# A change to a kernel

A Trainium2 kernel in raw Bass. Each change is traced through the code before it is run; then its result is given, and at the end why.

## The inputs

From the reference program:

~~~python
D_MODEL = 1024
BATCH = 1
SEQ = 256
DEPTH = 2
DEC_BATCH = 8
DEC_SEQ = 8
PAST_LEN = 1024
PAGE_SIZE = 128
F32 = jnp.float32
RMS_EPS = 1e-6
CONV_WIDTH = 4
SSD_HEADS = 8
SSD_HEAD_DIM = 64
SSD_INNER = SSD_HEADS * SSD_HEAD_DIM
SSD_GROUPS = 2
SSD_STATE = 64
SSD_CONV_DIM = SSD_INNER + 2 * SSD_GROUPS * SSD_STATE
SSD_CHUNK = 64
HG_HEADS = 4
HG_KEY = 128
HG_VAL = 128
HG_INNER = HG_HEADS * HG_VAL
HG_CHUNK = 16
MLA_HEADS = 8
MLA_Q_LORA = 256
MLA_KV_LORA = 256
MLA_NOPE = 64
MLA_ROPE = 32
MLA_V = 64
MLA_INNER = MLA_HEADS * MLA_V
ROPE_THETA = 10000.0
Q_BLOCK = 128
LRU_WIDTH = 512
LRU_BLOCKS = 8
LRU_BLOCK_DIM = LRU_WIDTH // LRU_BLOCKS
LRU_C = 8.0
N_BRANCH = 4
BRANCH_WIDTH = 512
IN_SIZES = (SSD_INNER, SSD_CONV_DIM, SSD_HEADS,
            HG_HEADS * HG_KEY, HG_HEADS * HG_KEY, HG_INNER, HG_INNER,
            MLA_Q_LORA, MLA_KV_LORA, MLA_ROPE,
            LRU_WIDTH, LRU_WIDTH,
            N_BRANCH * D_MODEL)
D_IN = sum(IN_SIZES)
MOE_GROUPS = 4
~~~

The reference program's inputs, by name, type and shape:

~~~text
x_prompt: float32 [1, 256, 1024]
x_sample: float32 [8, 8, 1024]
c_prompt: float32 [1, 1024]
c_sample: float32 [8, 1024]
cache_kv_latent: float32 [2, 80, 128, 256]
cache_k_rope: float32 [2, 80, 128, 32]
state_ssm: float32 [2, 8, 8, 64, 64]
state_ssm_conv: float32 [2, 8, 3, 768]
state_hgrn: float32 [2, 8, 4, 128, 128]
state_lru: float32 [2, 8, 512]
state_lru_conv: float32 [2, 8, 3, 512]
page_table: int32 [8, 8]
norm1_g: float32 [2, 1024]
norm2_g: float32 [2, 1024]
w_mod: float32 [2, 1024, 6144]
b_mod: float32 [2, 6144]
w_in: float32 [2, 1024, 9000]
ssd_conv_w: float32 [2, 4, 768]
ssd_conv_b: float32 [2, 768]
ssd_dt_bias: float32 [2, 8]
ssd_a_log: float32 [2, 8]
ssd_d: float32 [2, 8]
ssd_norm_g: float32 [2, 512]
hg_lb_raw: float32 [2, 512]
hg_norm_g: float32 [2, 128]
mla_q_norm_g: float32 [2, 256]
mla_w_uq: float32 [2, 256, 768]
mla_kv_norm_g: float32 [2, 256]
mla_w_ukv: float32 [2, 256, 1024]
lru_conv_w: float32 [2, 4, 512]
lru_conv_b: float32 [2, 512]
lru_w_r: float32 [2, 8, 64, 64]
lru_b_r: float32 [2, 512]
lru_w_i: float32 [2, 8, 64, 64]
lru_b_i: float32 [2, 512]
lru_a: float32 [2, 512]
w_branch: float32 [2, 4, 512, 1024]
w_out: float32 [2, 1024, 1024]
moe_w_grp: float32 [2, 1024, 4]
moe_b_grp: float32 [2, 4]
moe_w_rt: float32 [2, 1024, 32]
moe_b_rt: float32 [2, 32]
moe_w_gate: float32 [2, 32, 1024, 256]
moe_w_up: float32 [2, 32, 1024, 256]
moe_w_down: float32 [2, 32, 256, 1024]
final_norm_g: float32 [1024]
~~~

## The kernel

This version passes the check below. Parts that the changes do not touch are left out, as marked.

~~~python
from contextlib import ExitStack
import concourse.bass as bass
import numpy as np
from concourse import mybir
ALU = mybir.AluOpType
ACT = mybir.ActivationFunctionType
AX = mybir.AxisListType
F32 = mybir.dt.float32
I32 = mybir.dt.int32
U32 = mybir.dt.uint32
P = 128
DEPTH, D, SEQ, NB, TS = 2, 1024, 256, 8, 8
NSAMP = NB * TS
T = SEQ + NSAMP
KD = D // P
NREQ = 1 + NB
# ... lines 17 to 20 left out
NH, HD, NST = 8, 64, 64
# ... lines 22 to 24 left out
NEXP, HID = 32, 256
# ... lines 26 to 28 left out
BIG = 1e30
# ... lines 30 to 32 left out
NDENSE = 40
# ... lines 34 to 39 left out
        self.sem, self.n = sem, 0
    def link(self, eng, ins):
        self.n += 1
        ins.then_inc(self.sem, 1)
        eng.wait_ge(self.sem, self.n)
# ... lines 45 to 55 left out
    return K.nc.scalar.activation(out, total, ACT.Sqrt, bias=K.eps[:, 0:1], scale=1.0 / n)
# ... lines 57 to 62 left out
        mm = pe.matmul(K.ps[32 * q:32 * q + NREQ, bank, :], silu_c, panel[:, q * 512:(q + 1) * 512], start=first, stop=last)
# ... lines 64 to 68 left out
        ins = K.nc.vector.tensor_copy(dst[32 * q:32 * q + NREQ, part, :], K.ps[32 * q:32 * q + NREQ, bank, :])
# ... lines 70 to 72 left out
        ins = K.nc.scalar.copy(dst[32 * q:32 * q + NREQ, 0, :], K.ps[32 * q:32 * q + NREQ, bank, :])
# ... lines 74 to 76 left out
        mm = pe.transpose(K.ps[:, bank, m * P:(m + 1) * P], rows[:, part, m * P:(m + 1) * P], K.ident[:, :])
# ... lines 78 to 85 left out
    return K.nc.vector.scalar_tensor_tensor(out=K.gain[:, n], in0=K.mod[:, 24 * n + 8:24 * n + 16, :], scalar=1.0,
                                            in1=K.cols[:, c:c + 8].unsqueeze(2).to_broadcast([P, 8, NREQ]),
                                            op0=ALU.add, op1=ALU.mult)
def load_in_panel(K, sp, l, n, j, win):
    sp.dma_start(win[:, j], K.d["w_in"][l, n].rearrange("o p k n -> p (o k) n")).then_inc(K.sem(f"in_loaded{j}"), 16)
class Filler:
# ... lines 92 to 94 left out
        self.K, self.l, self.win, self.done, self.copied, self.loaded = K, l, win, 0, 0, IN_SLOTS
# ... lines 96 to 108 left out
    def products(self, pe, count):
        K = self.K
        for _ in range(min(count, self.TILES * KD - self.done)):
            i, k = self.done // KD, self.done % KD
            j = (self.FIRST + i) % IN_SLOTS
            if k == 0:
                pe.wait_ge(K.lsem(f"fl_loaded{j}"), 16 * (i // IN_SLOTS + 1))
                if i >= 2:
                    pe.wait_ge(K.lsem(f"fl_copied{i % 2}"), i // 2)
            mm = pe.matmul(K.ps[:, self.BANKS[i % 2], 0:T], self.win[:, j, k, :], K.h[:, k, :], start=(k == 0), stop=(k == KD - 1))
            if k == KD - 1:
                mm.then_inc(K.lsem("fl_done"), 1)
            self.done += 1
    def copy(self, act, count=1):
        K = self.K
        for _ in range(count):
            i = self.copied
            act.wait_ge(K.lsem("fl_done"), i + 1)
            K.nc.scalar.copy(K.proj[:, self.FIRST + i, :], K.ps[:, self.BANKS[i % 2], 0:T]).then_inc(K.lsem(f"fl_copied{i % 2}"), 1)
            self.copied += 1
# ... lines 129 to 134 left out
def sum_over_partitions(K, pe, out, tiles, start=True):
    for n, tile in enumerate(tiles):
        mm = pe.matmul(out, K.ones[:, :], tile, start=(n == 0), stop=(n == len(tiles) - 1))
# ... lines 138 to 144 left out
def normalise_on_vector(K, dve, link, n, tag, rstd):
    v, s = K.nc.vector, K.sem
    def scale(i):
        v.tensor_tensor(K.h[:, 2 * i:2 * i + 2, :], K.x[:, 2 * i:2 * i + 2, :],
                        rstd.unsqueeze(1).to_broadcast([P, 2, T]), ALU.mult).then_inc(s(tag + "_scaled"), 1)
# ... lines 150 to 211 left out
def projection_stage(K, l, G, win, wmod, F):
# ... lines 213 to 215 left out
    rows, wsm = spare_panel(wmod), wmod[:, 2, 0:KD * (ROPE + NH)].rearrange("p (k c) -> p k c", k=KD)
    dtt = wmod[0:NH, 2, 1024:1024 + 3 * T].rearrange("p (q t) -> p q t", q=3)
    with (K.tile("conv_in", [P, 10, NB, 3], F32) as cin, K.tile("conv_out", [P, 10, NREQ, 3], F32) as cout,
# ... lines 219 to 221 left out
        t = work[:, :].rearrange("p (n h t) -> p n h t", n=3, h=4)
        rstd = work[:, 0:T]
        @block.sync
        def _(sp):
# ... lines 226 to 232 stand in the diff
                load_in_panel(K, sp, l, slice(n, n + 1), n % IN_SLOTS, win)
                k = (n - 3) // IN_SLOTS
                if n == IN_SLOTS * k + 3 and 1 <= k < KD:
                    sp.wait_ge(s("late_used"), k)
                    load_late_mod(K, sp, l, slice(k, k + 1), wmod)
            h0T, h0 = ssd_states(K)
            sp.dma_start(h0T, K.d["ssm_T"][l]).then_inc(s("h0T_loaded"), 16)
            sp.dma_start(h0, K.d["ssm_P"][l]).then_inc(s("h0_loaded"), 16)
            F.load_first(sp)
        @block.tensor
        def _(pe):
# ... lines 244 to 251 left out
            for n in range(NDENSE):
# ... lines 253 to 277 left out
        def _(dve):
# ... lines 279 to 288 left out
            v.tensor_copy(K.dt[:, :], K.ps[ROPE:ROPE + NH, SMALL, 0:T]).then_inc(s("dt_copied"), 1)
# ... lines 290 to 303 left out
        def _(act):
# ... lines 305 to 310 left out
            def evacuate(n0, n1):
                for n in range(n0, n1):
                    act.wait_ge(s("in_tile_done"), n + 1)
                    a.copy(K.proj[:, n, :], K.ps[:, n % BANKS, 0:T]).then_inc(s("in_evacuated"), 1)
# ... lines 315 to 326 left out
            a.activation(dtt[:, 1, :], dtt[:, 0, :], ACT.Exp).then_inc(s("wend_exp"), 1)
# ... lines 328 to 335 left out
def conv_on_vector(K, dve, link, xx, cin, cout):
# ... lines 337 to 346 left out
    v.tensor_copy(cout[:, :, 1:NREQ, :], seg[:, :, :, TS:SEG])
# ... lines 348 to 359 left out
def dt_on_scalar(K, act, link, dtt):
    a, s = K.nc.scalar, K.sem
    act.wait_ge(s("dt_copied"), 1)
    link(a.activation(dtt[:, 0, :], K.dt[:, :], ACT.Identity, bias=K.cols[0:NH, C_DTB:C_DTB + 1]))
    link(a.activation(dtt[:, 1, :], dtt[:, 0, :], ACT.Abs))
    link(a.activation(K.acol[:, :], K.cols[0:NH, C_ALOG:C_ALOG + 1], ACT.Exp))
    link(a.activation(dtt[:, 1, :], dtt[:, 1, :], ACT.Exp, scale=-1.0))
    a.activation(dtt[:, 2, :], dtt[:, 1, :], ACT.Ln, bias=1.0).then_inc(s("dt_ready"), 1)
def dt_on_vector(K, dve, link, dtt):
    v, s = K.nc.vector, K.sem
# ... lines 370 to 378 stand in the diff
    v.tensor_tensor(K.wend[:, :], dtt[:, 1, :], K.dt[:, :], ALU.mult)
def hgrn_gates_on_scalar(K, act, link, G, t, lb):
    a, s, x = K.nc.scalar, K.sem, K.proj[:, HF0:HF0 + 4, :]
    act.wait_ge(s("lb_diff"), 1)
# ... lines 383 to 393 left out
def hgrn_gates_on_vector(K, dve, link, G, t, lb):
    v, s, x = K.nc.vector, K.sem, K.proj[:, HF0:HF0 + 4, :]
    bc = lambda c: c.unsqueeze(2).to_broadcast([P, 4, T])
    v.tensor_tensor(lb[:, 3, :], K.cols[:, C_HG1:C_HG1 + 4], K.cols[:, C_HG0:C_HG0 + 4], ALU.subtract
# ... lines 398 to 414 left out
    link(v.tensor_tensor(t[:, 1], t[:, 1], t[:, 0], ALU.subtract))
    link(v.tensor_tensor(t[:, 1], t[:, 1], t[:, 2], ALU.add))
    for h in range(4):
        v.tensor_tensor_scan(G.b[:, h, :], K.keep[:, :], t[:, 1, h, :], 0.0, ALU.mult, ALU.add)
# ... lines 419 to 422 left out
def ssd_stage(K, l, F):
    nc, s = K.nc, K.sem
    REG = ((0, P, 0, SEQ, 0), (P, P, P, P, SEQ), (SEQ, NSAMP, SEQ, NSAMP, SEQ + P))
    SC = SEQ + P + NSAMP
    ACS_BANKS = (4, 5, 0)
    with ExitStack() as e:
# ... lines 429 to 441 stand in the diff
        block = e.enter_context(nc.Block(no_gpsimd_drain=True))
        XB, BB, CB = K.proj[:, XBC0:XBC0 + 4], K.proj[:, XBC0 + 4], K.proj[:, XBC0 + 5]
        @block.sync
        def _(sp):
            F.load(sp, 7)
            sp.wait_ge(s("ssm_out_ready"), 1)
            sp.dma_start(K.d["o_ssm"][l], hout[:, :, :, :]).then_inc(s("ssm_stored"), 16)
            F.load(sp, 2)
            sp.wait_ge(s("ssm_stored"), 16)
        @block.tensor
        def _(pe):
            for r, (s0, n, _, _, _) in enumerate(REG):
# ... lines 454 to 460 stand in the diff
            for g in range(2):
                for s0, n, t0, m, c0 in REG:
                    mm = pe.matmul(K.ps[0:n, 4 + g, c0:c0 + m], BB[64 * g:64 * g + 64, s0:s0 + n],
# ... lines 464 to 473 stand in the diff
            pe.wait_ge(s("ssd_c_pad"), 1)
            for n in range(2):
                for j in range(4):
                    for g in range(2):
                        half = slice(64 * g, 64 * g + 64)
                        mm = pe.matmul(K.ps[32 * j:32 * j + 32, g, n * 256:(n + 1) * 256], c_pad[half, 4 * n + j, :],
# ... lines 480 to 506 stand in the diff
                for r in range(2):
                    mm = pe.matmul(K.ps[:, 3, q * NST:(q + 1) * NST], xw[:, r, q * P:(q + 1) * P],
                                   bT[:, r, 64 * g:64 * g + 64], start=(r == 0), stop=(r == 1))
            mm.then_inc(s("ssd_state_p"), 1)
            for q in range(4):
                g = q // 2
# ... lines 513 to 520 stand in the diff
        @block.vector
        def _(dve):
            v, link = nc.vector, lambda ins: K.vc.link(dve, ins)
            link(v.memset(c_pad, 0.0))
            v.tensor_copy(c_pad[:, :, 0:TS], CB[:, SEQ:T].rearrange("p (b t) -> p b t", t=TS)).then_inc(s("ssd_c_pad"), 1)
            v.memset(cbm[:, :, :], 0.0)
            v.memset(E[:, :, :], 0.0)
# ... lines 528 to 532 left out
            v.tensor_copy(bT[:, 0:2, :].rearrange("p r n -> p (r n)"), K.ps[:, 3, 0:2 * P])
            v.tensor_copy(bT[0:NSAMP, 2, :], K.ps[0:NSAMP, 3, 2 * P:3 * P])
            v.tensor_copy(rT[:, 0:2].rearrange("p r q h -> p (r q h)"), K.ps[:, 3, 3 * P:3 * P + 6 * NH])
            link(v.tensor_copy(rT[0:NSAMP, 2].rearrange("p q h -> p (q h)"), K.ps[0:NSAMP, 3, 3 * P + 6 * NH:3 * P + 9 * NH]))
            dve.sem_inc(s("ssd_tm_read"), 1)
            for out, q in ((xdt, 1), (xw, 2)):
                for r in range(3):
                    ins = v.tensor_tensor(out[:, r].rearrange("p (h d) -> p h d", h=NH),
                                          xT[:, r].rearrange("p (h d) -> p h d", h=NH),
                                          rT[:, r, q, :].unsqueeze(2).to_broadcast([P, NH, HD]), ALU.mult)
# ... lines 543 to 550 stand in the diff
                v.tensor_tensor(cbm[:, g, 0:SEQ + P], K.ps[:, 4 + g, 0:SEQ + P], K.causal[:, 0:SEQ + P], ALU.mult)
                link(v.tensor_tensor(cbm[0:NSAMP, g, SEQ + P:SC], K.ps[0:NSAMP, 4 + g, SEQ + P:SC],
                                     K.causal[0:NSAMP, SEQ + P:SC], ALU.mult))
# ... lines 554 to 567 stand in the diff
                link(v.tensor_tensor(K.proj[:, Z0 + q, SEQ:T], K.proj[:, Z0 + q, SEQ:T], yi[:, q, :], ALU.add))
# ... lines 569 to 575 stand in the diff
                    ins = v.tensor_scalar(E[0:n, h % 2, c0:c0 + m], K.ps[0:n, ACS_BANKS[h % 3], t0:t0 + m], rT[0:n, r, 0, h:h + 1],
                                          0.0, ALU.subtract, ALU.min)
                ins.then_inc(s("ssd_seg"), 1)
                if h >= 1:
# ... lines 580 to 588 stand in the diff
            dve.wait_ge(s("h0_loaded"), 16)
            dve.wait_ge(s("ssd_state_p"), 1)
            link(v.tensor_copy(hout[:, :, 0, :], K.ps[:, 3, 0:4 * NST].rearrange("p (q n) -> p q n", q=4)))
            for q in range(4):
# ... lines 593 to 600 stand in the diff
            for q in range(4):
                v.scalar_tensor_tensor(out=K.proj[:, Z0 + q, :], in0=K.proj[:, Z0 + q, :],
                                       scalar=K.cols[:, C_SSDN + q:C_SSDN + q + 1], in1=rstd,
                                       op0=ALU.mult, op1=ALU.mult)
            dve.wait_ge(s("ssd_state_used"), 4)
            dve.sem_inc(s("ssm_out_ready"), 1)
# ... lines 607 to 612 stand in the diff
            act.wait_ge(s("ssd_carried"), 1)
            for g in range(2):
                a.copy(carried[:, g].rearrange("p n c -> p (n c)"), K.ps[:, g, :]).then_inc(s("ssd_carried_copied"), 1)
            F.copy(act, 3)
            for h in range(NH):
                act.wait_ge(s("ssd_seg"), h + 1)
                a.activation(E[:, h % 2, :], E[:, h % 2, :], ACT.Exp).then_inc(s("ssd_E"), 1)
                if h in (3, 5, 7):
                    F.copy(act)
# ... lines 622 to 635 stand in the diff
    TILES = ((0, P), (P, P), (SEQ, NSAMP))
    with (K.tile("u_hg_D", [P, 3, 4, T], F32) as Dk, K.tile("hg_mask", [P, len(HG_LEVELS) - 1, T], I32) as mask,
          nc.Block(no_gpsimd_drain=True) as block):
        q = K.proj[:, HQ0:HQ0 + 4, :]
# ... lines 640 to 644 left out
        def halves(ap, L):
# ... lines 646 to 649 left out
            if L <= TS:
                return w[:, :, 0:L // 2], w[:, :, L // 2:L], w[:, :, L // 2 - 1:L // 2].to_broadcast([P, 4 * T // L, L // 2])
            return (w[:, :, :, 0:L // 2], w[:, :, :, L // 2:L],
                    w[:, :, :, L // 2 - 1:L // 2].to_broadcast([P, 4, SEQ // L, L // 2]))
# ... lines 654 to 664 left out
        def _(dve):
            v, link = nc.vector, lambda ins: K.vc.link(dve, ins)
            link(v.memset(G.A[:, :, SEQ:T], 0.0))
            def decays(n):
                L = HG_LEVELS[n]
# ... lines 670 to 672 left out
                v.tensor_tensor(d2, b2, ref, ALU.subtract).then_inc(s("hg_seg"), 1)
            def weights(n):
                L = HG_LEVELS[n]
# ... lines 676 to 711 left out
        def _(act):
            for n, L in enumerate(HG_LEVELS):
# ... lines 714 to 716 left out
                if n >= 1:
                    F.copy(act, 2 if n == 1 else n % 2)
        @block.tensor
        def _(pe):
            for h in range(4):
                for r, (t0, n) in enumerate(TILES):
                    mm = pe.matmul(gram(3, h, r), G.k[:, h, t0:t0 + n], q[:, h, t0:t0 + n], start=True, stop=True)
            mm.then_inc(s("hg_gram"), 1)
            F.products(pe, 16)
            for n, L in enumerate(HG_LEVELS):
                F.products(pe, 3)
# ... lines 728 to 731 left out
                for h in range(4):
# ... lines 733 to 735 left out
                    for r, (t0, w) in enumerate(TILES[:3 if L <= TS else 2]):
                        mm = pe.matmul(gram(3 * (n % 2), h, r), W[:, h, t0:t0 + w], W[:, h, t0:t0 + w],
                                       start=True, stop=True)
                mm.then_inc(s("hg_gram"), 1)
def hgrn_output_stage(K, l, G, F):
    nc, s = K.nc, K.sem
    REG = ((0, P), (P, P), (SEQ, NSAMP))
    with ExitStack() as e:
        sb = lambda n, sh: e.enter_context(K.tile("t_" + n, sh, F32))
# ... lines 745 to 751 stand in the diff
        O = K.proj[:, HQ0:HQ0 + 4, :]
        @block.sync
        def _(sp):
            for h in range(4):
                if h >= 2:
                    sp.wait_ge(s("hg_state_ready"), h - 1)
                sp.dma_start(s0[:, h % 2], K.d["hgrn"][l, h]).then_inc(s(f"hg_s0_loaded{h % 2}"), 16)
# ... lines 759 to 768 left out
        def _(dve):
# ... lines 770 to 780 left out
            v.tensor_tensor(prompt(kw), G.b[:, :, SEQ - 1:SEQ].to_broadcast([P, 4, SEQ]), prompt(G.b), ALU.subtract)
            v.tensor_tensor(sample(kw), bS[:, :, :, TS - 1:TS].to_broadcast([P, 4, NB, TS]), bS, ALU.subtract
# ... lines 783 to 786 left out
            for n, (dst, sig) in enumerate(((vT, "hg_vT"), (kwT, "hg_kwT"))):
                dve.wait_ge(s("hg_tm"), n + 1)
                v.tensor_copy(dst[:, 0:2].rearrange("p r h c -> p r (h c)"), K.ps[:, 0 + 3 * n:2 + 3 * n, :])
                v.tensor_copy(dst[0:NSAMP, 2].rearrange("p h c -> p (h c)"), K.ps[0:NSAMP, 2 + 3 * n, :]).then_inc(s(sig), 1)
            dve.wait_ge(s("hg_vT"), 1)
# ... lines 792 to 799 stand in the diff
                link(v.tensor_tensor(sout[:, h % 2, 1:NREQ], s0[:, h % 2], be[:, h].unsqueeze(2).to_broadcast([P, NB, P]), ALU.mult))
                dve.wait_ge(s("hg_o"), h + 1)
                B = 2 * (h % 2)
                v.tensor_copy(O[:, h, :], K.ps[:, B, 0:T]).then_inc(s("hg_o_copied"), 1)
                dve.wait_ge(s("hg_state"), h + 1)
                v.tensor_copy(sout[:, h % 2, 0], K.ps[:, B + 1, 2 * P:3 * P])
                so = sout[:, h % 2, 1:NREQ].rearrange("p (a b) n -> p a (b n)", a=2)
                v.tensor_tensor(so, so, K.ps[:, 4:6, :], ALU.add).then_inc(s("hg_state_ready"), 1)
# ... lines 808 to 811 left out
        def _(act):
# ... lines 813 to 821 left out
            F.copy(act, 2)
            for h in range(4):
                act.wait_ge(s("hg_carried"), h + 1)
                a.copy(carried[:, h % 2].rearrange("p n c -> p (n c)"), K.ps[:, 2 * (h % 2) + 1, 0:2 * P]
                       ).then_inc(s("hg_carried_copied"), 1)
                if h >= 2:
                    F.copy(act)
# ... lines 829 to 835 left out
        def _(pe):
# ... lines 837 to 846 left out
            F.products(pe, 8)
# ... lines 848 to 853 left out
            for h in range(4):
                B = 2 * (h % 2)
                F.products(pe, 4)
# ... lines 857 to 860 left out
                for b in range(NB):
                    r0, c0 = 32 * (b % 4), P * (b // 4)
                    mm = pe.matmul(K.ps[r0:r0 + 32, B + 1, c0:c0 + P], q_pad[:, h, b, :], s0[:, h % 2, b], start=True, stop=True)
                mm.then_inc(s("hg_carried"), 1)
                o = K.ps[:, B, :]
                pe.matmul(o[:, 0:P], vT[:, 0, h], G.A[:, h, 0:P], start=True, stop=True)
                pe.matmul(o[:, P:SEQ], vT[:, 0, h], G.A01[:, h], start=True, stop=False)
                pe.matmul(o[:, P:SEQ], vT[:, 1, h], G.A[:, h, P:SEQ], start=False, stop=True)
                pe.matmul(o[:, SEQ:T], vT[0:NSAMP, 2, h], G.A[0:NSAMP, h, SEQ:T], start=True, stop=False)
                pe.wait_ge(s("hg_carried_copied"), h + 1)
                for n in range(2):
                    mm = pe.matmul(o[:, SEQ + n * 32:SEQ + (n + 1) * 32], carried[:, h % 2, n], K.row_select[:, :],
                                   start=False, stop=(n == 1))
                mm.then_inc(s("hg_o"), 1)
                pe.matmul(K.ps[:, B + 1, 2 * P:3 * P], kwT[:, 0, h], vT[:, 0, h], start=True, stop=False)
                pe.matmul(K.ps[:, B + 1, 2 * P:3 * P], kwT[:, 1, h], vT[:, 1, h], start=False, stop=True)
                pe.wait_ge(s("hg_vm"), h + 1)
# ... lines 878 to 885 stand in the diff
            F.products(pe, 8)
            sum_of_squares(3)
            F.products(pe, 8)
LN_FLOOR = 1e-18
LOG_LN_FLOOR = -41.44653167389282
def lru_gates_on_scalar(K, act, link, U):
# ... lines 892 to 895 left out
    for n in range(8):
        dst, c0, c = (U.r, C_BR, n) if n < 4 else (U.i, C_BI, n - 4)
        act.wait_ge(s("lru_gates"), n + 1)
        a.activation(dst[:, c], K.ps[:, 3 + n % 2, 0:T], ACT.Sigmoid, bias=K.cols[:, c0 + c:c0 + c + 1]
# ... lines 900 to 911 left out
def lru_log_decay(K, dve, link, U):
# ... lines 913 to 918 left out
    v.tensor_tensor(U.r, U.r, U.soft[:, 3].unsqueeze(2).to_broadcast([P, 4, T]), ALU.mult).then_inc(s("lru_loga"), 1)
# ... lines 920 to 940 left out
def lru_scan(K, dve, link, U):
    v, s = K.nc.vector, K.sem
    row = lambda ap: ap.rearrange("p c t -> p (c t)")
    link(v.tensor_tensor_scan(row(U.X), row(U.r), row(U.t[:, :, :]), 0.0, ALU.mult, ALU.add))
    v.tensor_copy(U.out[:, :, 0:1], U.X[:, :, SEQ - 1:SEQ])
    v.tensor_copy(U.out[:, :, 1:NREQ], sample(U.X)[:, :, :, TS - 1]).then_inc(s("lru_out_ready"), 1)
# ... lines 947 to 950 left out
def mla_project_stage(K, l, A, F):
    nc, s = K.nc, K.sem
    with ExitStack() as e:
        sb = lambda n, sh: e.enter_context(K.tile("t_" + n, sh, F32))
# ... lines 955 to 957 left out
        U = Core()
        U.w, U.t = sb("lru_w", [P, 2, 4, P]), sb("lru_t", [P, 4, T])
        U.soft, U.h0, U.out = sb("lru_soft", [P, 4, 4]), sb("lru_h0", [P, 4, NB]), sb("lru_out", [P, 4, NREQ])
# ... lines 961 to 1025 left out
        def _(act):
            a, link = nc.scalar, lambda ins: K.ac.link(act, ins)
            act.dma_start(U.w[:, :, :, :], K.d["lru_w"][l]).then_inc(s("lru_w_loaded"), 16)
            act.dma_start(U.h0[:, :, :], K.d["lru_state"][l]).then_inc(s("lru_h0_loaded"), 16)
            act.wait_ge(s("mla_ss"), 1)
            root_of_mean(K, rstd[:, :, :], K.ps[:, 0:2, 0:T], 256).then_inc(s("mla_root"), 1)
            def copy_absorbed(heads):
                for h in heads:
                    act.wait_ge(s("q_abs_done"), h + 1)
                    a.copy(A.qa[:, :, h, :], K.ps[:, 2 + 2 * (h % 2):4 + 2 * (h % 2), 0:T]).then_inc(s("q_abs_copied"), 1)
# ... lines 1036 to 1097 left out
def mla_prompt_stage(K, l, A, F):
# ... lines 1099 to 1102 left out
    with K.tile("pr_stat", [P, 4, 4, 4], F32) as st, nc.Block(no_gpsimd_drain=True) as block:
# ... lines 1104 to 1180 left out
        def _(dve):
            v, link = nc.vector, lambda ins: K.vc.link(dve, ins)
            def less_maximum(n, g):
                q = 2 * n + g
                dve.wait_ge(s("pr_scores"), q + 1)
                own = scores(n, g, n)
# ... lines 1187 to 1240 left out
def page_numbers(K, eng, n, columns=slice(0, NPAGE)):
# ... lines 1242 to 1252 left out
def mla_sample_stage(K, l, A, F):
    nc, s = K.nc, K.sem
    NK, PAIRS, HALF = PAST + NSAMP, NB // 2, NPAGE // 2
    PER_HALF = 16 * 2 * HALF
    SCORES, OWN, OUT, TURNED = (1, 0), 2, 3, (4, 5)
    with ExitStack() as e:
        sb = lambda n, sh: e.enter_context(K.tile("t_" + n, sh, F32))
# ... lines 1260 to 1268 left out
        rows = lambda r: slice(r * NSAMP, (r + 1) * NSAMP)
# ... lines 1270 to 1283 left out
        def _(pe):
            def query(b, c):
                return qa_b[:, c, b] if c < 2 else qr_b[0][:, b]
            def score_own(n):
                for c in range(3):
                    own = K.proj[:, KVD0 + c, SEQ:T] if c < 2 else K.krope[:, SEQ:T]
# ... lines 1290 to 1347 left out
        def _(dve):
# ... lines 1349 to 1374 left out
            def store_o(n):
                dve.wait_ge(s("sa_o_turned"), n + 1)
                for r in range(2):
                    t0 = SEQ + (2 * n + r) * TS
# ... lines 1379 to 1540 left out
def residual(K, dve, src, tmp, g, m, read, count):
# ... lines 1542 to 1544 left out
    v.tensor_tensor(tmp[:, SEQ:T].rearrange("p (b t) -> p b t", t=TS), src[:, SEQ:T].rearrange("p (b t) -> p b t", t=TS),
                    K.mod[:, g, 1:NREQ].unsqueeze(2).to_broadcast([P, NB, TS]), ALU.mult).then_inc(read, 1)
    dve.wait_ge(read, count)
    return v.tensor_tensor(K.x[:, m, SEQ:T], K.x[:, m, SEQ:T], tmp[:, SEQ:T], ALU.add)
def router_stage(K, l, R):
    nc, s = K.nc, K.sem
    with ExitStack() as e:
        sb = lambda n, sh: e.enter_context(K.tile("t_" + n, sh, F32))
# ... lines 1553 to 1556 left out
        total, LT, rows = sb("rt_total", [1, 2 + MAX_PASS]), sb("rt_LT", [36, T]), sb("rt_rows", [P, 1, 512])
        block = e.enter_context(nc.Block(no_gpsimd_drain=True))
        REG = ((0, P), (P, P), (SEQ, NSAMP))
# ... lines 1560 to 1568 left out
        def _(pe):
            def turn_h(r):
                t0, n = REG[r]
# ... lines 1572 to 1603 left out
        def _(dve):
# ... lines 1605 to 1619 left out
            G, E = L[:, :, 0:4], L[:, :, 4:36].rearrange("p r (g e) -> p r g e", g=4)
# ... lines 1621 to 1655 left out
        def _(act):
# ... lines 1657 to 1660 left out
            def store_h(r):
                t0, n = REG[r]
# ... lines 1663 to 1666 left out
                act.dma_start(K.d["h_rows"][t0:t0 + n], hT[0:n, r, :]).then_inc(K.lsem("h_stored"), 16)
# ... lines 1668 to 1679 left out
def experts_stage(K, l, R, turn):
    nc, s = K.nc, K.sem
    PAIRS, QUADS, AHEAD = NEXP // 2, NEXP // 4, SLOTS // 2
    X, LIST, GU, HT, DN = 0, 2, 4, 5, 6
    with ExitStack() as e_:
        sb = lambda n, sh, dt=F32: e_.enter_context(K.tile("t_" + n, sh, dt))
# ... lines 1686 to 1689 left out
        slot, token, row = sb("ex_slot", [P, 4, PAIRS]), sb("ex_token", [P, PAIRS], U32), sb("ex_row", [P, PAIRS], U32)
# ... lines 1691 to 1733 left out
        def _(pe):
            def turn_x(p, half):
# ... lines 1736 to 1739 left out
                for k in range(4):
                    c0 = (4 * half + k) * P
# ... lines 1742 to 1844 left out
        def _(act):
            a = nc.scalar
            def copy_x(p):
                act.wait_ge(s("x_turned0"), p + 1)
                a.copy(xf[:, 0:4, :].rearrange("p k c -> p (k c)"), K.ps[:, X, :]).then_inc(s("xf_ready0"), 1)
            copy_x(0)
            for p in range(PAIRS):
# ... lines 1852 to 1860 left out
                a.copy(y[:, p % 2, 512:D], K.ps[:, DN + 1, :]).then_inc(s("y_high"), 1)
def combine_stage(K, l, R):
    nc, s = K.nc, K.sem
    yr = R.w_down[:, :, :, :].rearrange("p j a b -> p (j a b)")[:, 0:6 * D].rearrange("p (n r c) -> p n r c", n=2, r=3)
    REG, g, st = ((0, P), (P, P), (SEQ, NSAMP)), R.g, R.st
# ... lines 1866 to 1869 left out
    with K.tile("u_cb_tmp", [P, 2, KD, P], F32) as tmp, nc.Block(no_gpsimd_drain=True) as block:
        @block.sync
        def _(sp):
            for r, (t0, n) in enumerate(REG):
                sp.dma_start(yr[0:n, 0, r, :], K.d["rows"][t0:t0 + n]).then_inc(s(f"rows_loaded{r}"), 16)
        @block.vector
        def _(dve):
# ... lines 1877 to 1883 left out
            def onto_state(r):
                t0, n = REG[r]
# ... lines 1886 to 1906 left out
        def _(act):
            for r, (t0, n) in enumerate(REG):
                act.dma_start(yr[0:n, 1, r, :], K.d["rows"][T + t0:T + t0 + n]).then_inc(s(f"rows_loaded{r}"), 16)
            nc.scalar.activation(g[:, 3], g[:, 2], ACT.Exp)
            nc.scalar.activation(st[:, 4], st[:, 3], ACT.Exp).then_inc(s("cb_exp"), 1)
            for r, (t0, n) in enumerate(REG):
                act.wait_ge(s("x_ready"), r + 1)
                nc.scalar.activation(K.h[:, :, t0:t0 + n], K.x[:, :, t0:t0 + n], ACT.Square).then_inc(s("x_squared"), 1)
# ... lines 1915 to 1992 left out
def build(nc, d, n_pool):
    K = Core()
    K.nc, K.d, K.n_pool = nc, d, n_pool
    with ExitStack() as ctx:
        def sb(name, shape, dt=F32):
            return ctx.enter_context(nc.sbuf_tensor("s_" + name, shape, dt))
# ... lines 1999 to 2006 left out
        def end_phase(layer_too):
# ... lines 2008 to 2015 left out
            K.vc, K.ac = Chain(sem("dve_step")), Chain(sem("act_step"))
        K.sem, K.lsem = sem, layer_sems.get
        K.tile = lambda name, shape, dt=F32, **where: nc.sbuf_tensor(f"{name}_{K.layer}", shape, dt, **where)
        K.ps = ctx.enter_context(nc.psum_tensor("ps", [P, 8, 512], F32))
        K.x, K.wide = sb("x", [P, KD, T]), sb("proj_and_h", [P, NPROJ + KD, T])
        K.proj, K.h = K.wide[:, 0:NPROJ, :], K.wide[:, NPROJ:NPROJ + KD, :]
        K.krope = sb("krope", [P, T])
        K.cols, K.mod, K.gain = sb("cols", [P, NCOLS]), sb("mod", [P, 48, NREQ]), sb("gain", [P, 2, 8, NREQ])
        K.silu_c, K.fin, K.table = sb("silu_c", [P, KD, NREQ]), sb("fin", [P, KD]), sb("table", [1, NB * NPAGE], I32)
        consts = {}
        for name, arr in constants().items():
            if name in ("mask", "selhead", "selpair"):
                continue
            consts[name] = sb("k_" + name, list(arr.shape))
        K.ident, K.ones, K.causal, K.keep = (consts[n] for n in ("ident", "ones", "causal", "keep"))
        K.ownb, K.own = (consts[n] for n in ("ownb", "own"))
        K.cos, K.sin, K.sin_turned, K.turn, K.eye = (consts[n] for n in ("cos", "sin", "sin_turned", "turn", "eye"))
        K.row_select, K.eps, K.later, K.iota, K.slot, K.first_slot, K.token = (consts[n] for n in ("row_select", "eps", "later", "iota", "slot", "first_slot", "token"))
        K.consts_loaded = ctx.enter_context(nc.semaphore("consts_loaded"))
# ... lines 2035 to 2045 left out
        for l in range(DEPTH):
            K.layer, K.last = l, l == DEPTH - 1
            K.vc, K.ac = Chain(sem("dve_step")), Chain(sem("act_step"))
            of_merge = ExitStack()
            with K.tile("w_in_tiles", [P, IN_SLOTS, KD, P], F32) as win:
                F = Filler(K, l, win)
                with ExitStack() as e:
                    G = Core()
# ... lines 2054 to 2061 stand in the diff
                    G.A = e.enter_context(K.tile("hg_A", [P, 4, T], F32))
                    G.A01 = e.enter_context(K.tile("u_hg_A01", [P, 4, P], F32))
                    G.eye = K.eye
                    hgrn_scores_stage(K, l, G, F)
# ... lines 2066 to 2087 left out
            with ExitStack() as e:
                R = Core()
# ... lines 2090 to 2097 left out
                R.row = e.enter_context(K.tile("rt_row", [P, 3, NEXP], F32))
# ... lines 2099 to 2110 left out
def whole(t):
    return t[tuple(slice(None) for _ in t.shape)]
def constants():
    f = np.float32
    i, j = np.arange(P)[:, None], np.arange(P)[None, :]
# ... lines 2116 to 2124 left out
    selhead = np.zeros((NH, NH, P), f)
    selpair = np.zeros((NH, 4, P), f)
    for h in range(NH):
        selhead[h, h, :] = 1
        selpair[h, h // 2, 64 * (h % 2):64 * (h % 2) + 64] = 1
# ... lines 2130 to 2136 stand in the diff
    ang = (pos[None, :] * inv[:, None]).astype(f)
    cos, sin = (np.concatenate([g(ang), g(ang)]).astype(f) for g in (np.cos, np.sin))
    sin_turned = np.concatenate([-sin[:half], sin[half:]])
    turn = np.zeros((ROPE, ROPE), f)
# ... lines 2141 to 2145 left out
    for t0, n in ((0, P), (P, P), (SEQ, NSAMP)):
        a, b = i[:n], j[:, :n]
        eye[:n, t0:t0 + n] = a == b
        for q, L in enumerate(HG_LEVELS[:-1]):
            mask[:n, q, t0:t0 + n] = (a // L == b // L) & (a % L < L // 2) & (b % L >= L // 2)
    later = np.where(j > i, f(-BIG), f(0)).astype(f)
    own = np.full((P, NB // 2, NSAMP), -BIG, f)
    for b in range(NB):
        for h in range(MH):
            for t in range(TS):
                own[(b % 2) * NSAMP + h * TS + t, b // 2, b * TS:b * TS + t + 1] = 0
    iota = np.tile(np.arange(8, dtype=f), (P, 1))
    n = np.arange(CAP)
    slot = np.tile(np.argsort(8 * (n % 8) + (n + n // 8) % 8).astype(f), (P, 1))
    first_slot = np.tile(np.arange(NEXP, dtype=f) * CAP, (P, 1))
    token = i + np.array([[1, P + 1, SEQ + 1]], f)
    return dict(token=token.astype(f), row_select=row_select, eps=np.full((P, 1), EPS, f), ident=np.eye(P, dtype=f), ones=np.ones((P, P), f), causal=causal, selhead=selhead, selpair=selpair,
                keep=keep, ownb=ownb, cos=cos, sin=sin, sin_turned=sin_turned, turn=turn, eye=eye, mask=mask, later=later, own=own, iota=iota, slot=slot,
                first_slot=first_slot)
OUTS = {"o_y": (P, KD, T), "o_conv": (DEPTH, P, 10, NREQ, 3), "o_ssm": (DEPTH, P, 4, NREQ, NST),
        "o_hgrn": (DEPTH, 4, P, NREQ, P), "o_ckv": (DEPTH, P, 2, T), "o_krope": (DEPTH, ROPE, T),
        "o_lru": (DEPTH, P, 4, NREQ)}
SCRATCH = {"rows": ((2 * T, D), F32), "h_rows": ((T, D), F32)}
def lay_out(w):
# ... lines 2170 to 2177 left out
    rows = lambda a: a.reshape(Lr, -1, P).transpose(0, 2, 1)
# ... lines 2179 to 2200 left out
    S = A["state_ssm"]
# ... lines 2202 to 2205 left out
    C, R = A["cache_kv_latent"], A["cache_k_rope"]
# ... lines 2207 to 2214 left out
    U = A["mla_w_ukv"].reshape(Lr, 256, MH, 128)
# ... lines 2216 to 2245 left out
    return tuple(np.ascontiguousarray(a) for a in res)
# ... lines 2247 to 2259 left out
~~~

## The check

Each version is built for the chip and then run in the instruction-level simulator with its race detector on. The run must end, and the outputs must be finite and agree with the reference within bounds. A version can fail by a data race, a semaphore race, a deadlock, NaN or inf, wrong values, a read of memory that it has not written, or a refusal by the build. The simulator fills memory that was never written with NaN and refuses most reads of bytes that still belong to an earlier tile.

## Change 1, to the kernel above

~~~diff
--- before.py
+++ after.py
@@ -226,7 +226,8 @@
             for j in range(IN_SLOTS):
                 load_in_panel(K, sp, l, slice(j, j + 1), j, win)
             load_late_mod(K, sp, l, slice(0, 1), wmod)
-            sp.dma_start(K.selhead[:, :, :], K.d["k_selhead"]).then_inc(s("sel_loaded"), 16)
+            for r in range(2):
+                sp.dma_start(K.selhead[32 * r:32 * r + NH, :, :], K.d["k_selhead"]).then_inc(s("sel_loaded"), 16)
             sp.dma_start(K.selpair[:, :, :], K.d["k_selpair"]).then_inc(s("sel_loaded"), 16)
             for n in range(IN_SLOTS, NDENSE):
                 sp.wait_ge(s("in_tile_done"), n - IN_SLOTS + 1)
@@ -370,9 +371,9 @@
     dve.wait_ge(s("dt_ready"), 1)
     link(v.scalar_tensor_tensor(out=K.dt[:, :], in0=dtt[:, 0, :], scalar=0.0, in1=dtt[:, 2, :], op0=ALU.max, op1=ALU.add))
     link(v.tensor_scalar(dtt[:, 2, :], K.dt[:, :], K.acol[:, 0:1], -1.0, ALU.mult, ALU.mult))
-    link(v.tensor_tensor_scan(K.acs[:, :], K.keep[0:NH, :], dtt[:, 2, :], 0.0, ALU.mult, ALU.add))
-    v.tensor_tensor(dtt[:, 0, 0:SEQ], K.acs[:, SEQ - 1:SEQ].to_broadcast([NH, SEQ]), K.acs[:, 0:SEQ], ALU.subtract)
-    ac = K.acs[:, SEQ:T].rearrange("p (b t) -> p b t", t=TS)
+    link(v.tensor_tensor_scan(K.acs[0:NH, :], K.keep[0:NH, :], dtt[:, 2, :], 0.0, ALU.mult, ALU.add))
+    v.tensor_tensor(dtt[:, 0, 0:SEQ], K.acs[0:NH, SEQ - 1:SEQ].to_broadcast([NH, SEQ]), K.acs[0:NH, 0:SEQ], ALU.subtract)
+    ac = K.acs[0:NH, SEQ:T].rearrange("p (b t) -> p b t", t=TS)
     v.tensor_tensor(dtt[:, 0, SEQ:T].rearrange("p (b t) -> p b t", t=TS),
                     ac[:, :, TS - 1:TS].to_broadcast([NH, NB, TS]), ac, ALU.subtract).then_inc(s("wend_arg"), 1)
     dve.wait_ge(s("wend_exp"), 1)
@@ -429,13 +430,14 @@
         sb = lambda n, sh: e.enter_context(K.tile("t_" + n, sh, F32))
         xT, bT, rT = sb("ssd_xT", [P, 3, 512]), sb("ssd_bT", [P, 3, P]), sb("ssd_rT", [P, 3, 3, NH])
         xdt, xw = sb("ssd_xdt", [P, 3, 512]), sb("ssd_xw", [P, 3, 512])
-        bmask = sb("ssd_bmask", [NSAMP, 2, NB, NST])
+        bmask = sb("ssd_bmask", [NSAMP, 2, NB // 2, NST])
         cbm = sb("ssd_cbm", [P, 2, SC])
-        E, M = sb("ssd_E", [P, 2, SC]), sb("ssd_M", [P, 2, SC])
+        E, M = sb("ssd_E", [P, 2, SC]), sb("ssd_M", [P, 4, SC])
         h0T, h0 = ssd_states(K)
         hout = sb("ssd_hout", [P, 4, NREQ, NST])
         ep = sb("ssd_ep", [P, 4, NSAMP])
-        carried = sb("ssd_carried", [P, 2, 2, 256])
+        carried = K.proj[:, NDENSE + 10:NDENSE + 14, :].rearrange("p n t -> p (n t)")[:, 0:1024].rearrange(
+            "p (g n c) -> p g n c", g=2, n=2)
         zs, rstd = K.proj[:, HF0:HF0 + 4, :], K.proj[:, NPROJ - 3, :]
         c_pad = K.proj[:, NPROJ - 2, 0:NB * 32].rearrange("p (b t) -> p b t", b=NB)
         yi = K.proj[:, NPROJ - 1, 0:4 * NSAMP].rearrange("p (q t) -> p q t", q=4)
@@ -454,7 +456,7 @@
                 for c in range(4):
                     mm = pe.transpose(K.ps[0:n, r, c * P:(c + 1) * P], XB[:, c, s0:s0 + n], K.ident[:, :])
                 mm = pe.transpose(K.ps[0:n, 3, r * P:(r + 1) * P], BB[:, s0:s0 + n], K.ident[:, :])
-                for q, row in enumerate((K.acs, K.dt, K.wend)):
+                for q, row in enumerate((K.acs[0:NH, :], K.dt, K.wend)):
                     c0 = 3 * P + (r * 3 + q) * NH
                     mm = pe.transpose(K.ps[0:n, 3, c0:c0 + NH], row[:, s0:s0 + n], K.ident[0:NH, 0:NH])
             mm.then_inc(s("ssd_tm"), 1)
@@ -464,10 +466,10 @@
                                    CB[64 * g:64 * g + 64, t0:t0 + m], start=True, stop=True)
             mm.then_inc(s("ssd_cb"), 1)
             F.products(pe, 10)
-            pe.wait_ge(s("sel_loaded"), 32)
+            pe.wait_ge(s("sel_loaded"), 48)
             pe.wait_ge(s("ssd_tm_read"), 1)
             for q in range(4):
-                mm = pe.matmul(K.ps[:, 3, q * NSAMP:(q + 1) * NSAMP], K.selpair[:, q, :], K.acs[:, SEQ:T],
+                mm = pe.matmul(K.ps[:, 3, q * NSAMP:(q + 1) * NSAMP], K.selpair[:, q, :], K.acs[0:NH, SEQ:T],
                                start=True, stop=True)
             mm.then_inc(s("ssd_acspair"), 1)
             pe.wait_ge(s("h0T_loaded"), 16)
@@ -480,27 +482,29 @@
                                        h0T[half, 4 * n + j, :], start=True, stop=True)
             mm.then_inc(s("ssd_carried"), 1)
             F.products(pe, 14)
-            def spread_acs(h):
-                if h >= 3:
-                    pe.wait_ge(s("ssd_seg"), h - 2)
-                pe.matmul(K.ps[:, ACS_BANKS[h % 3], 0:T], K.selhead[:, h, :], K.acs[:, :], start=True, stop=True
-                          ).then_inc(s("ssd_acsb"), 1)
+            def spread_acs(q):
+                if q:
+                    pe.wait_ge(s("ssd_seg"), 2 * q - 1)
+                for h in (2 * q, 2 * q + 1):
+                    rows = slice(32 * (h % 2), 32 * (h % 2) + NH)
+                    mm = pe.matmul(K.ps[:, ACS_BANKS[h % 3], 0:T], K.selhead[rows, h, :], K.acs[rows, :], start=True, stop=True)
+                mm.then_inc(s("ssd_acsb"), 1)
             pe.wait_ge(s("ssd_cbm"), 1)
-            for h in range(2):
-                spread_acs(h)
+            pe.wait_ge(s("acs_twice"), 1)
+            spread_acs(0)
             pe.wait_ge(s("ssd_carried_copied"), 2)
-            spread_acs(2)
+            spread_acs(1)
             pe.wait_ge(s("ssd_ep"), 1)
             for q in range(4):
                 for n in range(2):
                     mm = pe.matmul(K.ps[:, 3, q * NSAMP + n * 32:q * NSAMP + (n + 1) * 32],
                                    carried[:, q // 2, n, (q % 2) * P:(q % 2 + 1) * P], K.row_select[:, :], start=True, stop=True)
             mm.then_inc(s("ssd_inter"), 1)
-            for h in range(NH):
-                F.products(pe, 3)
-                ssd_y(K, pe, h, REG, xdt, M)
-                if h + 3 < NH:
-                    spread_acs(h + 3)
+            for q in range(NH // 2):
+                F.products(pe, 6)
+                ssd_y(K, pe, q, REG, xdt, M)
+                if q + 2 < NH // 2:
+                    spread_acs(q + 2)
             pe.wait_ge(s("ssd_xw"), 1)
             for q in range(4):
                 g = q // 2
@@ -513,8 +517,11 @@
                 if q >= 2:
                     F.products(pe, 4)
                     pe.wait_ge(s("ssd_state_used"), q - 1)
-                pe.matmul(K.ps[:, 4 + q % 2, :], xw[0:NSAMP, 2, q * P:(q + 1) * P],
-                          bmask[:, g].rearrange("p b n -> p (b n)"), start=True, stop=True).then_inc(s("ssd_state"), 1)
+                for j in range(2):
+                    own = slice(32 * j, 32 * j + 32)
+                    mm = pe.matmul(K.ps[:, 4 + j, 256 * (q % 2):256 * (q % 2) + 256], xw[own, 2, q * P:(q + 1) * P],
+                                   bmask[own, g].rearrange("p b n -> p (b n)"), start=True, stop=True)
+                mm.then_inc(s("ssd_state"), 1)
             pe.wait_ge(s("ssd_sq"), 1)
             sum_over_partitions(K, pe, K.ps[:, 0, 0:T], [zs[:, q, :] for q in range(4)]).then_inc(s("ssd_ss"), 1)
             F.products(pe, 16)
@@ -543,8 +550,8 @@
                 if q == 1:
                     ins.then_inc(s("ssd_tm_copied"), 1)
             for g in range(2):
-                ins = v.tensor_tensor(bmask[:, g], bT[0:NSAMP, 2, 64 * g:64 * g + 64].unsqueeze(1).to_broadcast([NSAMP, NB, NST]),
-                                      K.ownb[:, :].unsqueeze(2).to_broadcast([NSAMP, NB, NST]), ALU.mult)
+                ins = v.tensor_tensor(bmask[:, g], bT[0:NSAMP, 2, 64 * g:64 * g + 64].unsqueeze(1).to_broadcast([NSAMP, NB // 2, NST]),
+                                      K.ownb[:, :].unsqueeze(2).to_broadcast([NSAMP, NB // 2, NST]), ALU.mult)
             ins.then_inc(s("ssd_xw"), 1)
             dve.wait_ge(s("ssd_cb"), 1)
             for g in range(2):
@@ -554,14 +561,14 @@
             dve.sem_inc(s("ssd_cbm"), 1)
             def decayed(h):
                 dve.wait_ge(s("ssd_E"), h + 1)
-                if h >= 2:
-                    dve.wait_ge(s("ssd_y"), h - 1)
-                v.tensor_tensor(M[:, h % 2, :], E[:, h % 2, :], cbm[:, h // 4, :], ALU.mult).then_inc(s("ssd_M"), 1)
+                if h >= 4:
+                    dve.wait_ge(s("ssd_y"), h // 2 - 1)
+                v.tensor_tensor(M[:, h % 4, :], E[:, h % 2, :], cbm[:, h // 4, :], ALU.mult).then_inc(s("ssd_M"), 1)
             def carried_y():
                 dve.wait_ge(s("ssd_inter"), 1)
                 link(v.tensor_tensor(yi, K.ps[:, 3, 0:4 * NSAMP].rearrange("p (q t) -> p q t", q=4), ep[:, :, :], ALU.mult))
             def pair_y(q):
-                dve.wait_ge(s("ssd_y"), 2 * q + 2)
+                dve.wait_ge(s("ssd_y"), q + 1)
                 link(v.scalar_tensor_tensor(out=K.proj[:, Z0 + q, :], in0=XB[:, q, :],
                                             scalar=K.cols[:, C_DSK + q:C_DSK + q + 1], in1=K.ps[:, 1 + q % 2, 0:T],
                                             op0=ALU.mult, op1=ALU.add))
@@ -569,7 +576,7 @@
                 v.tensor_tensor(K.proj[:, Z0 + q, :], K.proj[:, Z0 + q, :], zs[:, q, :], ALU.mult).then_inc(s("ssd_pair"), 1)
             dve.wait_ge(s("ssd_zs"), 1)
             for h in range(NH):
-                dve.wait_ge(s("ssd_acsb"), h + 1)
+                dve.wait_ge(s("ssd_acsb"), h // 2 + 1)
                 if h >= 2:
                     dve.wait_ge(s("ssd_M"), h - 1)
                 for r, (s0, n, t0, m, c0) in enumerate(REG):
@@ -580,9 +587,10 @@
                     decayed(h - 1)
                 if h == 2:
                     carried_y()
-                if h >= 3 and h % 2:
-                    pair_y(h // 2 - 1)
+                if h in (4, 6):
+                    pair_y(h // 2 - 2)
             decayed(NH - 1)
+            pair_y(2)
             pair_y(3)
             dve.wait_ge(s("ssd_pair"), 4)
             v.tensor_tensor(zs, K.proj[:, Z0:Z0 + 4, :], K.proj[:, Z0:Z0 + 4, :], ALU.mult).then_inc(s("ssd_sq"), 1)
@@ -593,8 +601,8 @@
                 end = ep[:, q, :].rearrange("p (b t) -> p b t", t=TS)[:, :, TS - 1:TS].to_broadcast([P, NB, NST])
                 link(v.tensor_tensor(hout[:, q, 1:NREQ, :], h0[:, q], end, ALU.mult))
                 dve.wait_ge(s("ssd_state"), q + 1)
-                v.tensor_tensor(hout[:, q, 1:NREQ, :], hout[:, q, 1:NREQ, :],
-                                K.ps[:, 4 + q % 2, :].rearrange("p (b n) -> p b n", b=NB), ALU.add
+                so = hout[:, q, 1:NREQ, :].rearrange("p (j b) n -> p j (b n)", j=2)
+                v.tensor_tensor(so, so, K.ps[:, 4:6, 256 * (q % 2):256 * (q % 2) + 256], ALU.add
                                 ).then_inc(s("ssd_state_used"), 1)
             dve.wait_ge(s("ssd_root"), 1)
             link(v.reciprocal(rstd, rstd))
@@ -607,6 +615,7 @@
         @block.scalar
         def _(act):
             a = nc.scalar
+            a.copy(K.acs[32:32 + NH, :], K.acs[0:NH, :]).then_inc(s("acs_twice"), 1)
             a.activation(zs, K.proj[:, Z0:Z0 + 4, :], ACT.Silu).then_inc(s("ssd_zs"), 1)
             act.wait_ge(s("ssd_acspair"), 1)
             a.activation(ep[:, :, :].rearrange("p q t -> p (q t)"), K.ps[:, 3, 0:4 * NSAMP], ACT.Exp).then_inc(s("ssd_ep"), 1)
@@ -622,14 +631,15 @@
             act.wait_ge(s("ssd_ss"), 1)
             root_of_mean(K, rstd, K.ps[:, 0, 0:T], 512).then_inc(s("ssd_root"), 1)
             F.copy(act, 3)
-def ssd_y(K, pe, h, REG, xdt, M):
-    q, s = h // 2, K.sem
-    if h % 2 == 0 and q >= 2:
+def ssd_y(K, pe, q, REG, xdt, M):
+    s = K.sem
+    if q >= 2:
         pe.wait_ge(s("ssd_pair"), q - 1)
-    pe.wait_ge(s("ssd_M"), h + 1)
+    pe.wait_ge(s("ssd_M"), 2 * q + 2)
     for r, (s0, n, t0, m, c0) in enumerate(REG):
-        mm = pe.matmul(K.ps[64 * (h % 2):64 * (h % 2) + 64, 1 + q % 2, t0:t0 + m], xdt[0:n, r, h * HD:(h + 1) * HD],
-                       M[0:n, h % 2, c0:c0 + m], start=(r != 1), stop=(r != 0))
+        for h in (2 * q, 2 * q + 1):
+            mm = pe.matmul(K.ps[64 * (h % 2):64 * (h % 2) + 64, 1 + q % 2, t0:t0 + m], xdt[0:n, r, h * HD:(h + 1) * HD],
+                           M[0:n, h % 4, c0:c0 + m], start=(r != 1), stop=(r != 0))
     mm.then_inc(s("ssd_y"), 1)
 def hgrn_scores_stage(K, l, G, F):
     nc, s = K.nc, K.sem
@@ -745,7 +755,7 @@
         vT, kwT = sb("hg_vT", [P, 3, 4, P]), sb("hg_kwT", [P, 3, 4, P])
         kw, q_pad = K.proj[:, HF0:HF0 + 4, :], sb("hg_q_pad", [P, 4, NB, 32])
         qe, carried = q_pad[:, :, :, 0:TS], sb("hg_carried", [P, 2, 2, P])
-        vm, s0 = sb("hg_vm", [NSAMP, 2, NB, P]), sb("hg_s0", [P, 2, NB, P])
+        vm, s0 = sb("hg_vm", [NSAMP, 2, NB // 2, P]), sb("hg_s0", [P, 2, NB, P])
         sout = sb("hg_sout", [P, 2, NREQ, P])
         be, rstd = sb("hg_be", [P, 4, NB]), sb("hg_rstd", [P, 4, T])
         block = e.enter_context(nc.Block(no_gpsimd_drain=True))
@@ -792,8 +802,8 @@
             for h in range(4):
                 if h >= 2:
                     dve.wait_ge(s("hg_state"), h - 1)
-                v.tensor_tensor(vm[:, h % 2], vT[0:NSAMP, 2, h].unsqueeze(1).to_broadcast([NSAMP, NB, P]),
-                                K.ownb[:, :].unsqueeze(2).to_broadcast([NSAMP, NB, P]), ALU.mult).then_inc(s("hg_vm"), 1)
+                v.tensor_tensor(vm[:, h % 2], vT[0:NSAMP, 2, h].unsqueeze(1).to_broadcast([NSAMP, NB // 2, P]),
+                                K.ownb[:, :].unsqueeze(2).to_broadcast([NSAMP, NB // 2, P]), ALU.mult).then_inc(s("hg_vm"), 1)
                 dve.wait_ge(s(f"hg_s0_loaded{h % 2}"), 16 * (h // 2 + 1))
                 if h >= 2:
                     dve.wait_ge(s(f"hg_stored{h % 2}"), 16 * (h // 2))
@@ -878,8 +888,9 @@
                 if h >= 1:
                     pe.wait_ge(s("hg_state_ready"), h)
                 for j in range(2):
-                    mm = pe.matmul(K.ps[:, 4 + j, :], kwT[0:NSAMP, 2, h],
-                                   vm[:, h % 2, 4 * j:4 * j + 4].rearrange("p b n -> p (b n)"), start=True, stop=True)
+                    own = slice(32 * j, 32 * j + 32)
+                    mm = pe.matmul(K.ps[:, 4 + j, :], kwT[own, 2, h], vm[own, h % 2].rearrange("p b n -> p (b n)"),
+                                   start=True, stop=True)
                 mm.then_inc(s("hg_state"), 1)
                 if h >= 1:
                     sum_of_squares(h - 1)
@@ -2054,8 +2065,8 @@
                     G.b, G.k = (e.enter_context(K.tile(n, [P, 4, T], F32)) for n in ("hg_b", "hg_k"))
                     with ExitStack() as of_ssd:
                         rows = lambda n, sh: of_ssd.enter_context(K.tile(n, sh, F32))
-                        K.dt, K.acs, K.wend, K.acol = rows("dt", [NH, T]), rows("acs", [NH, T]), rows("wend", [NH, T]), rows("acol", [NH, 1])
-                        K.selhead, K.selpair = rows("selhead", [NH, NH, P]), rows("selpair", [NH, 4, P])
+                        K.dt, K.acs, K.wend, K.acol = rows("dt", [NH, T]), rows("acs", [32 + NH, T]), rows("wend", [NH, T]), rows("acol", [NH, 1])
+                        K.selhead, K.selpair = rows("selhead", [32 + NH, NH, P]), rows("selpair", [NH, 4, P])
                         with K.tile("w_mod_panels", [P, 3, 2048], F32) as wmod:
                             projection_stage(K, l, G, win, wmod, F)
                         ssd_stage(K, l, F)
@@ -2130,7 +2141,7 @@
     keep = np.ones((P, T), f)
     keep[:, 0] = 0
     keep[:, SEQ::TS] = 0
-    ownb = (np.arange(NSAMP)[:, None] // TS == np.arange(NB)[None, :]).astype(f)
+    ownb = (np.arange(NSAMP)[:, None] // TS % (NB // 2) == np.arange(NB // 2)[None, :]).astype(f)
     pos = np.concatenate([np.arange(SEQ), PAST + np.arange(NSAMP) % TS]).astype(f)
     half = ROPE // 2
     inv = (f(10000.0) ** (-np.arange(half, dtype=f) * f(2.0) / f(ROPE))).astype(f)
~~~

### Trace

1. Hunks in order.
- `selhead` is loaded twice (partitions 0-7, 32-39); `sel_loaded` gets three DMAs.
- `dt_on_vector` uses `K.acs[0:NH]`.
- `bmask` halves, `M` has 4 slots, `carried` moves into `K.proj` tiles 50-53.
- The transposes and the `selpair` matmul read `acs[0:NH]`; the wait becomes 48.
- `spread_acs(q)` does two heads on row tiles 0 and 32, banks `ACS_BANKS[h % 3]`; new wait `acs_twice`; `ssd_y` runs per pair.
- State matmul q writes banks 4 and 5, columns `256*(q%2)` onward.
- Vector: `bmask` shape; new counts for `ssd_y` and `ssd_acsb`; `pair_y` moved; the state add reads `K.ps[:, 4:6, ...]`.
- Scalar: copy of `acs` to partitions 32-39.
- `ssd_y`: head loop inside the region loop.
- HGRN: `vm` halves; state matmuls use 32-row tiles.
- `acs`, `selhead` grow to 40 partitions; `ownb` is [64, 4].

2. `sel_loaded`: three DMAs of 16 give 48, the full count, and the printed wait is 48. Space: `M` gains 2×448×4 = 3584 bytes; `carried` frees 4096, `bmask` 2048, `vm` 4096. The added partitions cost no bytes per partition. The totals shrink.

3. The `acs` copy. Partitions 0-7 come from the scan in the previous block. The copy is first on ScalarE and carries the `acs_twice` increment. TensorE waits for it before `spread_acs(0)`. The earlier transposes read partitions 0-7 only, so they are disjoint from the write. Odd heads read `selhead` and `acs` both from partition 32, a legal row-tile start. Both ranges were written.

4. `spread_acs` banks. Heads 0..7 use banks 4, 5, 0, 4, 5, 0, 4, 5. The two heads of a pair always differ in bank.
- q=0: banks 4, 5, behind `ssd_cbm`.
- q=1: waits `ssd_seg` ≥ 1; head 3 overwrites bank 4, read by head 0's segment. Bank 0 is behind `ssd_carried_copied` 2.
- q=2: waits 3; bank 5 (head 1 read) and bank 0 (head 2 read) are covered.
- q=3: waits 5; banks 4 (head 3) and 5 (head 4) are covered.
While q=1 writes 0 and 4, VectorE can only be reading bank 5, since head 2 needs `ssd_acsb` ≥ 2. No bank is shared at that time.

5. Can the new counts deadlock? TensorE order: spread 0, spread 1, inter, y0, spread 2, y1, spread 3, y2, y3.
- y0 needs `ssd_M` 2: `decayed(1)` at h=2, needing `ssd_acsb` 2, already issued.
- `carried_y` at h=2 needs `ssd_inter`, issued before y0.
- h=4 needs `ssd_acsb` 3: spread 2 needs `ssd_seg` 3, met at h=2. `pair_y(0)` needs y0.
- y1 needs `ssd_M` 4 (h=4). Spread 3 needs `ssd_seg` 5 (h=4).
- `decayed(4)` at h=5 waits `ssd_y` 1; `decayed(6)` at h=7 waits 2. Each matches the last reader of slot h%4.
- y2 needs `ssd_pair` 1 and `ssd_M` 6 (h=6); y3 needs `ssd_pair` 2 (h=6) and `ssd_M` 8, given before `pair_y(2)`.
`F.products` totals 24 in the loop as before (4×6 for 8×3). The cumulative filler count before y0 is 30, inside tile 3; its k=0 wait needs tile 1 copied, done by `F.copy(act, 3)`. Before y1, 36: tile 4 needs tile 2, copied there too. Before y2, 42: tile 5 needs tile 3, copied at h=3. Before y3, 48: no new tile. No cycle forms.

6. `ssd_y` accumulation. Heads write partitions 0-63 and 64-127 of one bank. The Trainium skill, "PSUM — Partial Sum Buffer", states that a first matmul clears bits only over the quadrants it writes, so the interleaved heads are independent. Per head: r=0 starts columns 0-255, r=1 adds to 128-255, r=2 starts 256-319. The sums are right.

7. `ownb` and the 32-row tiles. Rows 32j..32j+31 are tokens of requests 4j..4j+3, and `row // 8 % 4` is the local request. Output j holds [4, 64] = 256 columns in bank 4+j. `so` splits the 8 requests as (j b), matching `K.ps[:, 4:6, ...]`. The HGRN form gives 4×128 = 512 columns per bank, with tiles j in different banks, and `hg_state_ready` ≥ h holds the rewrite until the read of both banks is done. The values agree.

8. `carried` takes 4×320 = 1280 ≥ 1024 floats at tiles 50-53. Whether these overlap filler tiles, `rstd`, `c_pad` or `yi` depends on `FIRST`, `TILES` and `NPROJ`, which are left out.

9. SSD state banks. Before, q used the whole bank 4 + q%2, so matmul q+1 wrote the other bank while VectorE read q. Now every q writes both banks and every add reads both.
- q=0: TensorE writes banks 4, 5, columns 0-255, all 128 partitions; `ssd_state` = 1.
- q=1: the wait sits under `if q >= 2:`, so nothing holds it; it writes banks 4, 5, columns 256-511.
- VectorE at q=0: `dve.wait_ge(s("ssd_state"), q + 1)` passes at 1, then reads `K.ps[:, 4:6, 0:256]`.
Does anything order that read against the q=1 matmuls? The read waits only for 1. The matmuls of q=1 wait on no VectorE semaphore raised after that read. The pair is unordered.
- q=2 waits `ssd_state_used` ≥ 1 (add 0 done) and writes columns 0-255, while add 1 reads columns 256-511 of the same banks.
- q=3 waits 2 and overlaps add 2 likewise.
The bytes are disjoint. The same skill page states that two engines on one bank × quadrant collide even at different addresses, and that guards go by bank. All four quadrants are shared here. Three TensorE-write, VectorE-read pairs on banks 4 and 5 have no order.

10. First write of these banks by q=0. The last earlier reads are the segments of heads 6 and 7. `ssd_y(3)` waits `ssd_M` 8, which follows `ssd_E` 8 and so `ssd_seg` 8; the state matmuls come later on TensorE. That edge is closed.

11. Weighing. Counts, shapes, accumulation flags and values close in steps 2 to 7. Step 8 stays open on unprinted constants. Step 9 is shown by printed lines: the state matmuls and the adds share banks 4 and 5 with no order between them. Whether they overlap in time depends on the schedule; q=2 is released exactly when add 0 ends, with add 1 following at once, so overlap is likely. The forecast is a PSUM bank conflict, reported as a data race in `ssd_stage`.

Verdict before the run: it fails with a data race (chance of passing: 25 in 100).

### Result

The version failed with a data race.

~~~text
PsumBankConflict: PSUM bank conflict (core 0): DVE READ(ps) and the earlier PE WRITE(ps) both use PSUM bank 4, partitions 0-31, and nothing orders them: the earlier instruction is PE instruction #593 and engine DVE is only synchronized with PE instructions through #592.
Prior Instruction I-1665 :  PE Matmult out=[dt.float32@ps_set+2304:[[4096, 128], [1, 256]]] in=[dt.float32@t_ssd_bmask_0_set:[[512, 32], [1, 256]], dt.float32@t_ssd_xw_0_set+1152:[[1536, 32], [1, 128]]] start_tensor_calc=True stop_tensor_calc=True tile_size=(32, 128) tile_position=(0, 0) 
Current Instruction I-1838 : DVE TensorTensor wait:S[ssd_state]>=1 out=[dt.float32@t_ssd_hout_0_set+64:[[2304, 128], [1, 512]]] in=[dt.float32@t_ssd_hout_0_set+64:[[2304, 128], [1, 512]], dt.float32@ps_set+2048:[[4096, 128], [512, 2], [1, 256]]] op=AluOpType.add  update:S[ssd_state_used]++1
~~~

## Trying a fix

Step 9 found it: PE #593, writing `ps_set+2304`, is the q=1, j=0 matmul (4*512+256). DVE's add 0 reads from `ps_set+2048` after `ssd_state` 1, hence #592 only. Matmuls 1 to 3 must each wait for `ssd_state_used` q, as HGRN's wait on `hg_state_ready` does.

~~~diff
--- before.py
+++ after.py
@@ -517,5 +517,6 @@
                 if q >= 2:
                     F.products(pe, 4)
-                    pe.wait_ge(s("ssd_state_used"), q - 1)
+                if q >= 1:
+                    pe.wait_ge(s("ssd_state_used"), q)
                 for j in range(2):
                     own = slice(32 * j, 32 * j + 32)
~~~

Each add q-1 now finishes before either matmul of q starts, so the q=1, q=2 and q=3 overlaps all close. Add q-1 needs `ssd_state` q, already issued, and nothing that TensorE issues later, so no cycle forms, and the filler products keep their counts and place. No space is added. The remaining risk is a second fault hidden behind this one, mainly the placement of `carried` in tiles 50-53 or a left-out use of `ownb`; neither looks likely. Chance of passing: 88 in 100.

The patched version passed the check.

The run confirms the order for the simulator; the patched version was not run on a chip. The patch cures the fault and keeps the change, giving up the overlap of add q-1 with the matmuls of q. "Matmuls 1 to 3 must each wait" is too strong: q=0 and q=1 write disjoint columns, so holding add 0 until both are written would also order that pair.

## Why change 1 failed

The Trainium skill, "PSUM — Partial Sum Buffer", has the rule: two engines on one bank × quadrant at once collide even at disjoint columns. Before the change `4 + q % 2` put neighbouring trips in different banks, so a wait for the add two trips back was enough. On a chip an overlap raises `PSUM_COLLISION` (status 1004) and the read mostly returns wrong data, so the harm is real (not run).

The trace in hindsight. The forecast before the change was run was right, and step 9 decided it. The q=2 and q=3 overlaps that it also named were not reported, since the run ended at the first; the waits in the patched version order them too.

Step 11 is false in one point: add 1 does not follow add 0 at once, since the linked multiply `link(v.tensor_tensor(hout[:, q, 1:NREQ, :], h0[:, q], end, ALU.mult))` for q=1 runs between them. Step 11 also leaned on overlap in time being likely, whereas the message objects to the missing order alone: "nothing orders them".

Step 8 rested on left-out constants; the patched version keeps `carried` in the same tiles and passes, so that doubt closes for the simulator. Step 5's filler counts took left-out lines as given; the patched version keeps those counts and ends.

To carry over. When a change turns PSUM double-buffering by bank into double-buffering by column range inside one bank, list for each trip the banks TensorE writes and the banks another engine reads or writes, and check that a semaphore separates them per bank × quadrant, since disjoint columns give no protection.
